# A change to a kernel

A Trainium2 kernel in raw Bass. Each change is traced through the code before it is run; then its result is given, and at the end why.

## The inputs

From the reference program:

~~~python
D_MODEL = 1024
BATCH = 1
SEQ = 256
DEPTH = 1
D_MIX = D_MODEL
D_NSA = D_MIX // 2
D_CONV = D_MIX - D_NSA
HEAD_DIM = 64
N_HEADS = D_NSA // HEAD_DIM
N_KV = 2
REP = N_HEADS // N_KV
KV_W = N_KV * HEAD_DIM
N_GATES = 3 * N_HEADS
D_IN = D_NSA + 6 * KV_W + N_GATES + 3 * D_CONV
L_CMP = 32
S_CMP = 16
L_SLC = 64
N_SEL = 16
WINDOW = 512
Q_BLOCK = 128
CMP_HIDDEN = 256
CONV_W = 3
D_FF = 2816
N_BUCKETS = 32
MAX_DIST = 128
RMS_EPS = 1e-6
NEG = -1e30
FORCE_BONUS = 1e4
N_META = 16
CONV_CH = 512
CONV_KERNEL = 31
RWKV_WIDTH = 512
RWKV_HEAD = 64
RWKV_HEADS = RWKV_WIDTH // RWKV_HEAD
RANK_W = 64
RANK_A = 64
RANK_G = 128
N_BRANCH = 2
SHIFT_TOTAL = 3 * RWKV_WIDTH + RANK_W + RANK_A + RANK_G
IN_SPLITS = [CONV_CH, 2 * CONV_CH, 2 * CONV_CH + SHIFT_TOTAL]
IN_TOTAL = 2 * CONV_CH + SHIFT_TOTAL + N_BRANCH * D_MODEL
RWKV_SPLITS = [RWKV_WIDTH, 2 * RWKV_WIDTH, 3 * RWKV_WIDTH, 3 * RWKV_WIDTH + RANK_W, 3 * RWKV_WIDTH + RANK_W + RANK_A]
PEER_HEADS = 8
PEER_NKEYS = 128
def setup_inputs(seed=0):
    out = dict(first_inputs(seed))
    for name, value in second_inputs(seed + 1).items():
        if name != "x":
            out[name + "_2"] = value
    return out
def setup_inputs(seed=0):
    import zlib
    import numpy as np
    out = dict(_drawn_inputs(seed))
    spreads = {}
    factors = {'g_mix_2': 6.993,
     'conv_b_2': 64.0,
     'conv_ln_g_2': 64.0,
     'conv_ln_b_2': 64.0,
     'w_up_2': 64.0,
     'a0_2': 4.683,
     'a_up_2': 4.959,
     'k_k_2': 64.0,
     'k_a_2': 7.468,
     'gn_g_2': 64.0,
     'gn_b_2': 64.0,
     'g_ffn_2': 42.656,
     'g_final_2': 31.536,
     'conv_w_2': 3.877,
     'w_conv_out_2': 3.268,
     'w0_2': 6.573,
     'w_q_2': 5.719,
     'sub_keys_2': 5.628,
     'expert_u_2': 6.911,
     'expert_v_2': 5.537}
    for name, (base, spread) in spreads.items():
        noise = np.random.default_rng([zlib.crc32(name.encode()), seed]).standard_normal(out[name].shape)
        drawn = base * np.exp(spread * noise) if base else spread * noise
        out[name] = jnp.asarray(drawn.astype(out[name].dtype))
    for name, factor in factors.items():
        out[name] = (out[name] * factor).astype(out[name].dtype)
    return out
~~~

## The kernel

This version passes the check below. Parts that the changes do not touch are left out, as marked.

~~~python
import numpy as np
import concourse.bass as bass
import concourse.mybir as mybir
from contextlib import ExitStack
P = 128
D = 1024
KD = D // P
TX = 256
N_META = 16
T2 = TX + N_META
TW = KD * P
RING = 3
BODY = 6
HD = 64
N_HEADS = 8
# ... lines 16 to 21 left out
EPS = 1e-6
SCALE = HD ** -0.5
Z1 = 24
# ... lines 25 to 45 left out
KEPT, N_KEPT = layout([
# ... lines 47 to 51 left out
FIRST, N_FIRST = layout([("ffn_conv", 3 * 2 * NF), ("pe", 32), ("gates", KD * 24), ("w2k", 256), ("w2v", 128),
                         ("onehot", 512), ("flip", P)])
SECOND, N_SECOND = layout([("conv_w", 4 * TAPS), ("wa_up", 512), ("g_up", 512), ("scanmask", T2)])
# ... lines 55 to 80 left out
def bass_transformer_pair(nc, x_t, meta_t, kept, first, second, rel, w1_in, w1_cmp, w1_out, w1_ffn,
                          w2_in, w2_mid, w2_out, w2_q, w2_sub, experts, out_t, bias_rows):
    with ExitStack() as ctx:
        def sb(name, shape, dt=F32):
            return ctx.enter_context(nc.sbuf_tensor(name, shape, dt))
        def sem(name):
            return ctx.enter_context(nc.semaphore(name))
        ring = sb("ring", [P, RING, TW])
        w_hi = sb("w_hi", [P, RING, TW], F32R)
        w_lo = sb("w_lo", [P, RING, TW], F32R)
        kept_sb = sb("kept_sb", [P, N_KEPT])
        hx = sb("hx", [P, KD, T2])
        x_hi = sb("x_hi", [P, KD, T2], F32R)
        x_lo = sb("x_lo", [P, KD, T2], F32R)
        h_hi = sb("h_hi", [P, 2, TX], F32R)
        h_lo = sb("h_lo", [P, 2, TX], F32R)
        sq = sb("sq", [P, KD, T2])
        rms = sb("rms", [P, T2])
        zeros = sb("zeros", [P, P])
        big = sb("big", [P, NE * TX])
        psum = ctx.enter_context(nc.psum_tensor("psum", [P, 8, 512], F32))
# ... lines 102 to 111 left out
        hx1 = hx[:, :, N_META:T2]
        first_sb = carve(NE * TX - N_SECOND - N_FIRST, N_FIRST)
        second_sb = carve(NE * TX - N_SECOND, N_SECOND)
        def colv(name, a=0, b=None):
            for part, sbuf in ((KEPT, kept_sb[:]), (FIRST, first_sb), (SECOND, second_sb)):
                if name in part:
                    o, w = part[name]
                    return sbuf[:, o + a:o + (w if b is None else b)]
        const = colv
# ... lines 121 to 125 left out
        z1 = room(Z1, TX)
# ... lines 127 to 133 left out
        gates = room(2, 24)
        zbuf = room(2, REP, TX)
        zbuf_c = room(REP, N_CMP)
        red = room(3, 24)
# ... lines 138 to 143 left out
        brow = room(512)
# ... lines 145 to 149 left out
        param_loaded = sem("param_loaded")
        x_loaded = sem("x_loaded")
# ... lines 152 to 160 left out
        tile_landed = [sem(f"tile_landed{s}") for s in range(RING)]
# ... lines 162 to 165 left out
        coef_low = sem("coef_low")
        tiles_used = sem("tiles_used")
        dve_step = sem("dve_step")
        norm_squares = sem("norm_squares")
        norm_sums = sem("norm_sums")
# ... lines 171 to 178 stand in the diff
        brow_sum = sem("brow_sum")
        brow_ready = sem("brow_ready")
        brow_stored = sem("brow_stored")
        bias_loaded = sem("bias_loaded")
        bias_turned = sem("bias_turned")
# ... lines 184 to 287 left out
        meta_loaded = sem("meta_loaded")
# ... lines 289 to 372 left out
        B_IN1, B_CMP, B_OUT1, B_FFN = base[:4]
        B_IN2, B_MID, B_OUT2, B_Q, B_SUB, B_EXP = base[4:]
        def trip(v, i=None, per=BODY):
            return v if i is None else i * per + v
        N_TILES = B_EXP + 2 * NE
        def split_high(act, n, i=None):
            act.wait_ge(tile_landed[n % RING], trip(16 * (n // RING + 1), i, 16 * BODY // RING))
            if n >= RING:
                act.wait_ge(tiles_used, trip(n - RING + 1, i))
            act.activation(w_hi[:, n % RING, :], ring[:, n % RING, :], ACT.Copy).then_inc(high_ready, 1)
        def low_wait(eng, n, i=None):
            if n % RING == 2:
                eng.wait_ge(low_ready2, trip(n // RING + 1, i, BODY // RING))
            else:
                eng.wait_ge(low_ready, trip(n // RING * 2 + n % RING + 1, i, BODY // RING * 2))
        def split_low(eng, n, i=None, slots=(0, 1), per=BODY):
            if n % RING in slots:
                eng.wait_ge(high_ready, trip(n + 1, i, per))
                eng.tensor_tensor(w_lo[:, n % RING, :], ring[:, n % RING, :], w_hi[:, n % RING, :].bitcast(F32),
                                  ALU.subtract).then_inc(low_ready2 if n % RING == 2 else low_ready, 1)
# ... lines 393 to 399 stand in the diff
            "p (a b) -> p a b", a=2)
        branch_in = lambda q: conv_y[:, 2 * q:2 * q + 2, N_META:T2] if q < 2 else mid[:, 2 * q - 4:2 * q - 2, :]
        def pieces(b, count, eng, body):
            trips = count // BODY
            if trips > 1:
                with eng.Fori(0, trips) as i:
                    for k in range(BODY):
                        body(k, i)
            for k in range(trips * BODY if trips > 1 else 0, count):
                body(k, None)
# ... lines 410 to 420 stand in the diff
                sp.dma_start(ring[:, n % RING, :], src[t]).then_inc(tile_landed[n % RING], 16)
# ... lines 422 to 428 stand in the diff
                trips = (count - t0) // BODY
                if trips > 1:
                    with sp.Fori(0, trips) as i:
                        for k in range(BODY):
                            load_tile(src, b + t0 + k, i * BODY + (t0 + k), i)
# ... lines 434 to 436 left out
            sp.wait_ge(norm_out, 9)
            sp.dma_start(out_t, sq[:, :, 0:TX]).then_inc(out_stored, 16)
            sp.wait_ge(out_stored, 16)
        @block.gpsimd
        def _(pool):
            pool.memset(zeros[:], 0.0).then_inc(zeros_ready, 1)
            pool.wait_ge(zeros_ready, 1)
            pool.memset(oh_tab[32:33, :], NEG).then_inc(neg_row, 1)
            pool.wait_ge(brow_ready, 1)
            pool.dma_start(bias_rows, brow[0:N_HEADS, :]).then_inc(brow_stored, 16)
            pool.wait_ge(brow_stored, 16)
            rows = bias_rows.tensor
            pool.dma_start(bias_up, bass.AP(tensor=rows, offset=0, ap=[[1, P], [512, N_HEADS], [1, 3 * P]])).then_inc(bias_loaded, 16)
            def pool_splits(n0, n1):
                n0 += (2 - n0) % RING
                count = (n1 - n0 + RING - 1) // RING
                trips = count // 2
                if trips > 1:
                    with pool.Fori(0, trips) as i:
                        for k in range(2):
                            split_low(pool, n0 + RING * k, i, (2,))
                for k in range(2 * trips if trips > 1 else 0, count):
                    split_low(pool, n0 + RING * k, None, (2,))
            pool_splits(0, B_IN2 + 2)
            pool.wait_ge(norm_out, 8)
            pool.memset(z2[:, :, 0:1], 0.0).then_inc(pads_zeroed, 1)
            pool.memset(glu[:, :, 0:TAPS - 1], 0.0).then_inc(pads_zeroed, 1)
            pool_splits(B_IN2 + 2, B_MID + 10)
            pool.wait_ge(k_formed, 1)
            pool.wait_ge(cexp_ready, 4)
            pool.tensor_tensor(kappa_end, k_new, e_end, ALU.mult).then_inc(kappa_ready, 1)
            pool.tensor_tensor(kappa, k_new, e_neg, ALU.mult).then_inc(kappa_ready, 1)
# ... lines 469 to 494 left out
            def pick(n, i=None):
                at = 4 * n + 3 if i is None else i * 16 + (4 * n + 3)
                pool.tensor_copy(pick_now[:, n % 4, :].unsqueeze(2), chosen_t[:, 0:3:2, bass.ds(at, 1)]).then_inc(pick_copied, 1)
            def fourth(n, i=None):
                pool.wait_ge(pick_copied, trip(n + 1, i, 4))
                pool.wait_ge(gates_done, trip(n + 1, i, 4))
# ... lines 501 to 510 left out
            pool_splits(B_V + 2, N_TILES)
        @block.tensor
        def _(pe):
            def norm_pe(n, width, bank):
                for k in range(KD):
                    pe.wait_ge(norm_squares, KD * n + k + 1)
                    mm = pe.matmul(psum[:, bank, 0:width], const("ones"), sq[:, k, 0:width],
                                   start=(k == 0), stop=(k == KD - 1))
                mm.then_inc(norm_sums, 1)
# ... lines 520 to 526 stand in the diff
                                       start=(n == 0), stop=(n == 3 * len(chunks) - 1))
                        n += 1
                return mm
            def zero_y():
                for m in range(4):
                    pe.matmul(psum[:, 4 + m, :], zeros[:], kept_sb[:, 0:512], start=True, stop=False, skip_group_check=True)
            def down(slot, par):
                for m in range(KD):
                    for w, h in ((w_hi, h_hi), (w_hi, h_lo), (w_lo, h_hi)):
# ... lines 536 to 557 stand in the diff
                for j in range(4):
                    slot = tile_split(pe, B_CMP + kv * 4 + j)
                    for r in range(4):
                        for n, (w, x) in enumerate(((w_hi, x_hi), (w_hi, x_lo), (w_lo, x_hi))):
                            mm = pe.matmul(psum[0:2 * N_CMP, kv, 0:2 * P], x[:, 4 * kv + j, r * 2 * N_CMP:(r + 1) * 2 * N_CMP],
                                           w[:, slot, 2 * r * P:2 * (r + 1) * P],
                                           start=(j + r + n == 0), stop=(j + r + n == 8))
                    mm.then_inc(tiles_used, 1)
            for b, zt in enumerate((ZVS, ZVW)):
                for kt in range(2):
                    mm = pe.transpose(psum[:, 4, (b * 2 + kt) * P:(b * 2 + kt + 1) * P],
                                      z1[:, zt, kt * P:(kt + 1) * P], const("ident"))
            mm.then_inc(vtok_sum, 1)
            pe.wait_ge(cmp_hid_ready, 2)
            for kv in range(2):
                for c in range(2):
                    mm = pe.transpose(psum[:, 2, (2 * kv + c) * 32:(2 * kv + c) * 32 + 2 * N_CMP],
                                      cmp_act[0:2 * N_CMP, kv, c * P:(c + 1) * P], const("ident")[0:2 * N_CMP, 0:2 * N_CMP])
            mm.then_inc(cmp_hid_sum, 1)
            pe.wait_ge(cmp_hid_ready, 3)
            for c in range(2):
                pe.matmul(psum[:, 5, 0:2 * N_CMP], colv("w2k", c * P, (c + 1) * P), cmp_hid[:, 0, c, :],
                          start=(c == 0), stop=(c == 1))
            for g in range(N_KV):
                for c in range(2):
                    mm = pe.matmul(psum[0:N_CMP, 5, 64 + g * HD:64 + (g + 1) * HD],
                                   cmp_hid[:, 1, c, g * N_CMP:(g + 1) * N_CMP], colv("w2v", c * HD, (c + 1) * HD),
# ... lines 585 to 591 stand in the diff
                          start=True, stop=True).then_inc(bias_turned, 1)
            batches = [0]
            def logits(gi):
                qt, g = gi // 2, gi % 2
                half = slice(g * HD, (g + 1) * HD)
                nk = P * (qt + 1)
                for b, kt in enumerate((ZKS, ZKW)):
                    if gi > 0:
                        pe.wait_ge(logits_ready, 3 * (gi - 1) + b + 1)
                    for i in range(REP):
                        mm = pe.matmul(psum[:, 2 * b + i // 2, (i % 2) * TX:(i % 2) * TX + nk],
                                       z1[half, ZQ + i, qt * P:(qt + 1) * P], z1[half, kt, 0:nk], start=True, stop=True)
# ... lines 604 to 621 left out
            def attend(gi):
# ... lines 623 to 632 left out
                else:
                    pe.wait_ge(brow_ready, 1)
                dst = psum[g * HD:(g + 1) * HD, 7, :]
                n = 0
                for b in range(2):
                    for kt in range(qt + 1):
                        pe.matmul(dst, v_tok[:, b, kt, g * HD:(g + 1) * HD], probs_t[:, gi % 2, n, :],
                                  start=(n == 0), stop=False)
# ... lines 641 to 648 stand in the diff
                if gi < 3:
                    logits(gi + 1)
                attend(gi)
            for m in range(KD):
                slot = tile_split(pe, B_OUT1 + m)
                if m >= 4:
                    pe.wait_ge(out1_ready, m - 3)
                project(slot, psum[:, m % 4, 0:TX], TX, first=None if m else X_MIX).then_inc(tiles_used, 1)
            norm_pe(1, TX, 4)
            norm_pe(2, TX, 0)
            pe.wait_ge(zeros_ready, 1)
            zero_y()
            def ffn_up(j, k0, i=None):
                for half in range(2):
                    slot = tile_split(pe, B_FFN + k0 + half, i)
# ... lines 664 to 668 left out
                    project(slot, psum[:, bank, 0:TX], TX, first=X_NORM2 if j + half == 0 else None).then_inc(tiles_used, 1)
            def ffn_down(j, k0, i=None):
                slot = tile_split(pe, B_FFN + k0, i)
                pe.wait_ge(hidden_low, j + 1 if i is None else i * 2 + (j + 1))
                return down(slot, j % 2)
            ffn_up(0, 0)
            with pe.Fori(0, (NF - 2) // 2) as i:
                for s in range(2):
                    ffn_up(s + 1, 2 + 3 * s, i)
                    ffn_down(s, 4 + 3 * s, i).then_inc(tiles_used, 1)
            ffn_up(NF - 1, 3 * NF - 4)
            ffn_down(NF - 2, 3 * NF - 2).then_inc(tiles_used, 1)
            ffn_down(NF - 1, 3 * NF - 1).then_inc(tiles_used, 1)
            norm_pe(3, TX, 0)
            norm_pe(4, T2, 7)
            def in2(k, i=None):
                slot = tile_split(pe, B_IN2 + k, i)
                pe.wait_ge(in2_copied, trip(k + 1, i))
                project(slot, psum[:, k % BODY, 0:T2], T2, first=X_NORM4 if k == 0 else None).then_inc(tiles_used, 1)
            pieces(B_IN2, 22, pe, in2)
            def output_gate(g, bank):
                slot = tile_split(pe, B_MID + g)
                project(slot, psum[:, bank, 0:TX], TX, t0=N_META).then_inc(tiles_used, 1)
# ... lines 692 to 721 left out
            for tg in range(3):
# ... lines 723 to 808 left out
                for c in range(nt // CH):
                    slot = 8 if tg and c == 0 else c
# ... lines 811 to 840 left out
            for m in range(KD):
                if m >= 4:
                    pe.wait_ge(merged_ready, m - 3)
                slot = tile_split(pe, B_MID + 16 + m)
                b0 = 2 * (m % 4)
                project(slot, psum[:, b0, 0:TX], TX, range(4), first=None if m else X_BRANCH)
                project(slot, psum[:, b0 + 1, 0:TX], TX, range(4, 8), first=None if m else X_BRANCH).then_inc(tiles_used, 1)
            for m in range(KD):
                slot = tile_split(pe, B_OUT2 + m)
                project(slot, psum[:, m, 0:TX], TX, first=None if m else X_MERGED).then_inc(tiles_used, 1)
            norm_pe(5, TX, 0)
            for m in range(16):
                slot = tile_split(pe, B_Q + m)
                if m >= 4:
                    pe.wait_ge(q_copied, m - 3)
                project(slot, psum[:, m % 4, 0:TX], TX, first=None if m else X_NORM5).then_inc(tiles_used, 1)
            for n in range(2):
                slot = tile_split(pe, B_SUB + n)
# ... lines 859 to 870 left out
                mm.then_inc(tiles_used, 1)
            pe.wait_ge(score_copied, 8)
            def expert_up(e, i=None):
                slot = tile_split(pe, B_EXP + e, i)
                pe.wait_ge(expert_act, trip(e + 1, i))
                project(slot, psum[:, e % BODY, 0:TX], TX).then_inc(tiles_used, 1)
# ... lines 877 to 894 left out
            def expert_down(e, i=None):
                slot = tile_split(pe, B_V + e, i)
                pe.wait_ge(coef_low, trip(e + 1, i))
                down(slot, e % 2).then_inc(tiles_used, 1)
# ... lines 899 to 902 left out
        def _(dve):
# ... lines 904 to 908 left out
            def norm_scale(n, width, bank, total=D, eps=EPS):
                dve.wait_ge(norm_sums, n + 1)
                dve.tensor_scalar(rms[:, 0:width], psum[:, bank, 0:width], 1.0 / total, eps,
                                  ALU.mult, ALU.add).then_inc(norm_mean, 1)
                dve.wait_ge(norm_root, n + 1)
                step(dve.reciprocal(rms[:, 0:width], rms[:, 0:width]))
            def norm_pre(n, src, width, bank, gain, done=norm_part):
                norm_scale(n, width, bank)
                for k in range(KD):
                    ins = dve.scalar_tensor_tensor(out=sq[:, k, 0:width], in0=src[:, k, :], scalar=colv(gain, k, k + 1),
                                                   in1=rms[:, 0:width], op0=ALU.mult, op1=ALU.mult)
                    if done is norm_part and k % 2:
                        ins.then_inc(norm_part, 1)
                if done is not norm_part:
                    ins.then_inc(done, 1)
            def low_x(s, src):
                for q in range(4):
# ... lines 926 to 928 left out
                    dve.tensor_tensor(x_lo[:, 2 * q:2 * q + 2, 0:w], x, x_hi[:, 2 * q:2 * q + 2, 0:w].bitcast(F32),
                                      ALU.subtract).then_inc(x_split, 1)
            def low_norm(s, width):
                low_x(s, lambda q: sq[:, 2 * q:2 * q + 2, 0:width])
            def norm_post(n, y, width, bank, gain):
                norm_scale(n, width, bank)
                step(dve.tensor_tensor(y, y, rms[:, 0:width].unsqueeze(1).to_broadcast([P, KD, width]), ALU.mult))
                for k in range(KD):
                    ins = dve.scalar_tensor_tensor(out=hx1[:, k, :], in0=y[:, k, :], scalar=colv(gain, k, k + 1),
# ... lines 938 to 961 stand in the diff
                        q = slice(half * HD, (half + 1) * HD)
                        src = z1[q, ZKC + 2 * kv + g, half * 16:half * 16 + 16 * N_CMP].rearrange("p (n r) -> p r n", r=16)
                        ins = dve.tensor_tensor(cmp_in[q, kv, :, g * N_CMP:(g + 1) * N_CMP], src,
                                                colv("pe", kv * 16, kv * 16 + 16)[q].unsqueeze(2).to_broadcast([HD, 16, N_CMP]),
                                                ALU.add)
            ins.then_inc(cmp_blocks, 1)
            low_x(X_CMP, cmp_quarter)
            for j in range(8):
                split_low(dve, B_CMP + j + 2)
# ... lines 971 to 976 left out
            def short_conv():
# ... lines 978 to 988 left out
                dve.tensor_tensor(mix[:, 4:8, :], mix[:, 4:8, :], z1[:, ZB:ZB + 4, :], ALU.mult).then_inc(conv_ready, 1)
            def logits_max(b, z, bias, bank_ap):
                step(dve.scalar_tensor_tensor(out=z, in0=bank_ap, scalar=SCALE, in1=bias, op0=ALU.mult, op1=ALU.add))
                step(dve.tensor_reduce(red[:, b, 0:REP], z, AX, ALU.max))
                dve.tensor_scalar(red[:, b, 4:8], red[:, b, 0:REP], -1.0, None, ALU.mult).then_inc(logits_ready, 1)
            def gated(b, z, branch, qt, g, n, mask=None):
                step(dve.reciprocal(red[:, b, 12:16], red[:, b, 8:12]))
                f = red[:, b, 16:20]
                step(dve.tensor_tensor(f, red[:, b, 12:16], gates[:, qt, branch * 8 + 4 * g:branch * 8 + 4 * g + 4], ALU.mult))
                if mask is not None:
                    step(dve.tensor_scalar(red[:, b, 20:24], f, mask, None, ALU.mult))
                    f = red[:, b, 20:24]
# ... lines 1001 to 1007 stand in the diff
                nk = P * (qt + 1)
                heads = slice(4 * g, 4 * g + 4)
                for b in range(2):
                    dve.wait_ge(logits_sum, 3 * gi + b + 1)
                    if gi > 0 and b == 0:
# ... lines 1013 to 1030 left out
            dve.sem_inc(ffn_conv_g, 2)
            dve.sem_inc(ffn_conv_u, 2)
            def ffn_dve(j, i=None):
# ... lines 1034 to 1059 left out
                dve.tensor_tensor(h_lo[:, par, :], ffn_h[:, par, :], h_hi[:, par, :].bitcast(F32), ALU.subtract).then_inc(hidden_low, 1)
# ... lines 1061 to 1066 left out
            dve.wait_ge(tiles_used, B_FFN + 3 * NF)
# ... lines 1068 to 1128 left out
            dve.tensor_tensor(chunks(e_end), chunks(cum)[:, :, CH - 1:CH].to_broadcast([P, 4 * NCH, CH]), chunks(cum),
                              ALU.subtract).then_inc(cums_ready, 1)
# ... lines 1131 to 1215 left out
            dve.tensor_tensor(conv_y, conv_y, rms[:].unsqueeze(1).to_broadcast([P, 4, T2]),
                              ALU.subtract).then_inc(cv_diff, 1)
            split_low(dve, B_MID + 10)
            dve.wait_ge(cv_sum, 2)
            dve.tensor_scalar(rms[:], psum[:, 7, 0:T2], 1.0 / 512, LN_EPS, ALU.mult, ALU.add).then_inc(cv_mean, 1)
# ... lines 1221 to 1239 left out
            dve.tensor_tensor(mid, gn_d[:, :, N_META:T2], gmul[:, :, N_META:T2], ALU.mult).then_inc(mid_ready, 1)
# ... lines 1241 to 1243 left out
            for m in range(KD):
                split_low(dve, B_MID + 16 + m + 2)
                b0 = 2 * (m % 4)
                dve.wait_ge(tiles_used, B_MID + 16 + m + 1)
# ... lines 1248 to 1252 left out
            for m in range(KD):
                split_low(dve, B_OUT2 + m + 2)
                dve.wait_ge(tiles_used, B_OUT2 + m + 1)
                dve.tensor_tensor(hx1[:, m, :], psum[:, m, 0:TX], hx1[:, m, :], ALU.add).then_inc(out2_added, 1)
# ... lines 1257 to 1294 left out
            for qt in range(2):
# ... lines 1296 to 1307 left out
                dve.tensor_tensor(pick_s, pick_s, soft[:, 0].unsqueeze(2).to_broadcast([P, 8, TOPK]),
                                  ALU.subtract).then_inc(pick_shift, 1)
# ... lines 1310 to 1342 left out
            def gated_acts(n, i=None):
                t0 = 4 * n if i is None else i * 16 + 4 * n
                dve.wait_ge(gates_done, trip(n + 3, i, 4))
# ... lines 1346 to 1348 left out
            dve.sem_inc(gates_used, 4)
# ... lines 1350 to 1358 left out
            def low_coef(e, i=None):
                dve.wait_ge(coef_high, trip(e + 1, i))
                dve.tensor_tensor(h_lo[:, e % 2, :], act_all[:, trip(e, i), :], h_hi[:, e % 2, :].bitcast(F32),
                                  ALU.subtract).then_inc(coef_low, 1)
# ... lines 1363 to 1370 left out
            dve.wait_ge(tiles_used, B_V + NE)
            for m in range(4):
                dve.tensor_tensor(hx1[:, 2 * m:2 * m + 2, :], psum[:, 4 + m, :].rearrange("p (a b) -> p a b", a=2),
                                  hx1[:, 2 * m:2 * m + 2, :], ALU.add).then_inc(out3_added, 1)
            norm_pre(6, hx1, TX, 0, "final", norm_out)
        @block.scalar
        def _(act):
            def norm_act(src, width, ready):
                for q in range(4):
                    ready(q)
                    act.activation(sq[:, 2 * q:2 * q + 2, 0:width], src[:, 2 * q:2 * q + 2], ACT.Square).then_inc(norm_squares, 2)
            def norm_root_act(n, width):
                act.wait_ge(norm_mean, n + 1)
                act.activation(rms[:, 0:width], rms[:, 0:width], ACT.Sqrt).then_inc(norm_root, 1)
            def high_x(s, src, ready=None):
                for q in range(4):
                    if ready is not None:
                        ready(q)
                    x = src(q)
# ... lines 1390 to 1409 stand in the diff
                for j in range(4):
                    split_high(act, B_CMP + 4 * kv + j + 2)
                act.wait_ge(tiles_used, B_CMP + 4 * (kv + 1))
                act.activation(cmp_act[0:2 * N_CMP, kv, :], psum[0:2 * N_CMP, kv, 0:2 * P],
                               ACT.Gelu_apprx_tanh).then_inc(cmp_hid_ready, 1)
            act.wait_ge(cmp_hid_sum, 1)
            act.activation(cmp_hid.rearrange("p a b c -> p (a b) c"), psum[:, 2, 0:P].rearrange("p (a b) -> p a b", a=4)[:, :, 0:2 * N_CMP],
                           ACT.Copy).then_inc(cmp_hid_ready, 1)
            for n in range(6):
                act.wait_ge(bias_turned, n + 1)
                act.activation(bias_t.rearrange("p h k -> p (h k)")[:, n * 512:(n + 1) * 512], psum[:, BIAS_BANKS[n], :],
                               ACT.Copy).then_inc(bias_ready, 1)
# ... lines 1422 to 1427 left out
            for gi in range(4):
# ... lines 1429 to 1437 left out
                for n in range(2 * (qt + 1) + 1):
                    rows = N_CMP if n == 2 * (qt + 1) else P
                    act.wait_ge(turned, batches[0] + 1)
                    act.activation(probs_t[0:rows, gi % 2, n, :], psum[0:rows, 5 + batches[0] % 2, :],
                                   ACT.Copy).then_inc(turned_copied, 1)
# ... lines 1443 to 1445 left out
                act.activation(mix[half, 0:REP, qt * P:(qt + 1) * P],
                               psum[half, 7, :].rearrange("p (a b) -> p a b", a=REP), ACT.Copy).then_inc(heads_ready, 1)
            act.wait_ge(heads_ready, 4)
            act.wait_ge(conv_ready, 1)
            high_x(X_MIX, lambda q: mix[:, 2 * q:2 * q + 2, :])
            for m in range(KD):
                split_high(act, B_OUT1 + m + 2)
                act.wait_ge(tiles_used, B_OUT1 + m + 1)
                act.activation(sq[:, m, 0:TX], psum[:, m % 4, 0:TX], ACT.Square).then_inc(norm_squares, 1)
                act.activation(y1[:, m, :], psum[:, m % 4, 0:TX], ACT.Copy).then_inc(out1_ready, 1)
# ... lines 1456 to 1462 stand in the diff
                par = j % 2
                act.wait_ge(ffn_taps, trips(2, j + 1))
                for half in range(2):
                    split_high(act, B_FFN + (3 * j + 1 if j else 2) + half, i)
                    act.wait_ge(tiles_used, trips(BODY, B_FFN + (3 * j + half if j else half + 1)))
                    act.activation(ffn_c[:, par, half, :], psum[:, 2 * par + half, 0:TX], ACT.Copy,
                                   scale=taps[:, par, 3 * half + 2:3 * half + 3]).then_inc(ffn_scaled, 1)
                act.wait_ge(ffn_conv_g, trips(2, j + 3))
                act.activation(ffn_g[:, par, :], ffn_c[:, par, 0, :], ACT.Gelu_apprx_tanh).then_inc(ffn_gelu, 1)
                if j > 0:
                    split_high(act, B_FFN + 3 * j + 3, i)
                act.wait_ge(ffn_whole, trips(2, j + 1))
                act.activation(h_hi[:, par, :], ffn_h[:, par, :], ACT.Copy).then_inc(hidden_high, 1)
            ffn_act(0)
            with act.Fori(0, (NF - 2) // 2) as i:
                ffn_act(1, i)
                ffn_act(2, i)
            ffn_act(NF - 1)
            split_high(act, B_FFN + 3 * NF + 1)
            norm_act(y1, TX, lambda q: act.wait_ge(ffn_copied, q + 1))
            norm_root_act(3, TX)
# ... lines 1484 to 1490 stand in the diff
                split_high(act, B_IN2 + k + 2, i)
                act.wait_ge(tiles_used, trip(B_IN2 + k + 1, i))
                act.activation(z2[:, trip(k, i), 1:T2 + 1], psum[:, k % BODY, 0:T2], ACT.Copy).then_inc(in2_copied, 1)
            with act.Fori(0, 2) as i:
                for k in range(BODY):
                    in2(k, i)
            act.wait_ge(in2_copied, BODY + 12)
            act.activation(z2[:, 4:8, 1:T2 + 1], z2[:, 4:8, 1:T2 + 1], ACT.Sigmoid).then_inc(glu_sig, 1)
# ... lines 1499 to 1501 left out
            for g in range(8):
                split_high(act, B_MID + g + 2)
                act.wait_ge(tiles_used, B_MID + g + 1)
                act.activation(gate_z[:, g, :], psum[:, (22 + g) % BODY, 0:TX], ACT.Sigmoid).then_inc(in2_copied, 1)
            act.wait_ge(shifted, 1)
            act.activation(z2[0:HD, 20, 1:T2 + 1], z2[0:HD, 20, 1:T2 + 1], ACT.Tanh).then_inc(lowrank_ready, 1)
            act.activation(z2[:, 21, 1:T2 + 1], z2[:, 21, 1:T2 + 1], ACT.Sigmoid).then_inc(lowrank_ready, 1)
            for n, (dst, b) in enumerate(((logdec, "w0"), (a_gate, "a0"))):
                for m in range(4):
                    act.wait_ge(up_sum, 4 * n + m + 1)
                    act.activation(dst[:, m, :], psum[:, 4 * n + m, 0:T2], ACT.Sigmoid,
                                   bias=colv(b, m, m + 1)).then_inc(up_ready, 1)
            act.wait_ge(kk_raw, 1)
            act.activation(sq4, kk, ACT.Square).then_inc(kk_squares, 1)
            for m in range(4):
                act.wait_ge(up_sum, 9 + m)
                act.activation(gmul[:, m, :], psum[:, m, 0:T2], ACT.Copy).then_inc(up_ready, 1)
# ... lines 1519 to 1522 left out
            act.activation(e_neg, cum, ACT.Exp, scale=-1.0).then_inc(cexp_ready, 1)
# ... lines 1524 to 1526 left out
            for tg in range(3):
                nt = min(P, T2 - tg * P)
                for n in range(4):
                    act.wait_ge(tm_sum, 4 * tg + n + 1)
                    act.activation(tm[0:nt, n, :], psum[0:nt, n, :], ACT.Copy).then_inc(tm_ready, 1)
                for hh in range(2):
                    u = 2 * tg + hh
                    def power(k, bank, dst):
                        act.wait_ge(pow_sum, 5 * u + k)
                        act.activation(gram[0:nt, dst, :, 0:nt], by_head(psum[0:nt, bank, :])[:, :, 0:nt],
                                       ACT.Copy).then_inc(pow_ready, 1)
                    act.wait_ge(mv_sum, u + 1)
                    act.activation(ycol[0:nt, :, 0:HD], tm[0:nt, 0, 4 * hh * HD:4 * (hh + 1) * HD].rearrange("p (h k) -> p h k", h=4),
                                   ACT.Copy).then_inc(y_ready, 1)
                    act.activation(ycol[0:nt, :, HD:P], by_head(psum[0:nt, 1, :])[:, :, 0:HD], ACT.Copy).then_inc(y_ready, 1)
# ... lines 1542 to 1546 left out
                    if tg < 2:
                        for p in range(2):
                            act.wait_ge(fg_sum, 2 * u + p + 1)
                            act.activation(g_c[:, 2 * hh + p].rearrange("p a b -> p (a b)"), psum[:, (7, 3)[p], :],
                                           ACT.Copy).then_inc(g_ready, 1)
# ... lines 1552 to 1556 left out
            act.activation(rms[:], rms[:], ACT.Sqrt).then_inc(cv_root, 1)
            act.wait_ge(gn_mean, 1)
            act.activation(gn_s, gn_s, ACT.Sqrt).then_inc(gn_root, 1)
            for g in range(8, 16):
                if g >= 10:
                    split_high(act, B_MID + g + 2)
                act.wait_ge(tiles_used, B_MID + g + 1)
                act.activation(gate_z[:, g, :], psum[:, g % 4, 0:TX], ACT.Sigmoid).then_inc(gate_sig, 1)
            act.wait_ge(cv_scaled, 1)
            for m in range(4):
                act.activation(conv_y[:, m, :], conv_y[:, m, :], ACT.Silu, scale=colv("ln_g", m, m + 1),
                               bias=colv("ln_b", m, m + 1)).then_inc(cv_out, 1)
            act.wait_ge(cv_out, 4)
            act.wait_ge(mid_ready, 1)
            high_x(X_BRANCH, branch_in)
            for m in range(KD):
                split_high(act, B_MID + 16 + m + 2)
            act.wait_ge(tiles_used, B_MID + 3 * KD)
            high_x(X_MERGED, lambda q: merged[:, 2 * q:2 * q + 2, :], lambda q: act.wait_ge(merged_ready, 2 * q + 2))
            for m in range(KD):
# ... lines 1577 to 1583 stand in the diff
                act.activation(query[:, m, :], psum[:, m % 4, 0:TX], ACT.Copy).then_inc(q_copied, 1)
            for n in range(2):
                split_high(act, B_SUB + n + 2)
                for qt in range(2):
                    for b in range(2):
                        if qt + b == 2:
                            act.wait_ge(tiles_used, B_SUB + n + 1)
                        else:
                            act.wait_ge(score_sum, 3 * n + 2 * qt + b + 1)
                        act.activation(score[:, qt, 8 * n + 4 * b:8 * n + 4 * b + 4, :].rearrange("p a b -> p (a b)"),
                                       psum[:, 4 * qt + b, :], ACT.Copy).then_inc(score_copied, 1)
            act.sem_inc(expert_act, BODY)
            def expert(e, i=None):
                split_high(act, B_EXP + e + 2, i)
                act.wait_ge(tiles_used, trip(B_EXP + e + 1, i))
                act.activation(act_all[:, trip(e, i), :], psum[:, e % BODY, 0:TX], ACT.Gelu).then_inc(expert_act, 1)
# ... lines 1600 to 1617 left out
            act.sem_inc(gates_done, 2)
# ... lines 1619 to 1624 left out
            def first_keys(n, i=None):
                act.wait_ge(off_ready, trip(n + 1, i, 4))
                act.wait_ge(gates_done, trip(n + 1, i, 4))
                for t in range(2):
                    at = 4 * n + t if i is None else i * 16 + (4 * n + t)
                    ins = act.activation(hot_1[:, n % 2, t, :], off_1[:, n % 4, t, :].bitcast(F32), ACT.Relu,
                                         scale=chosen_t[:, 1, bass.ds(at, 1)], bias=chosen_t[:, 0, bass.ds(at, 1)])
# ... lines 1632 to 1642 left out
            def high_coef(e, i=None, first=False):
                if not first:
                    act.wait_ge(tiles_used, trip(B_V + e - 1, i))
                act.activation(h_hi[:, e % 2, :], act_all[:, trip(e, i), :], ACT.Copy).then_inc(coef_high, 1)
# ... lines 1647 to 1655 left out
            norm_act(hx1, TX, lambda q: act.wait_ge(out3_added, q + 1))
            norm_root_act(6, TX)
def kernel(**inputs):
# ... lines 1659 to 1678 left out
    w1_in = tiles(np.concatenate(heads + pairs + [w[:, kv0 + 4 * HD:gate0], w[:, gate0 + 24:]], 1))
# ... lines 1680 to 1706 left out
    kept, first, second = (np.concatenate([columns[name] for name in part], 1) for part in (KEPT, FIRST, SECOND))
# ... lines 1708 to 1731 left out
~~~

## The check

Each version is built for the chip and then run in the instruction-level simulator with its race detector on. The run must end, and the outputs must be finite and agree with the reference within bounds. A version can fail by a data race, a semaphore race, a deadlock, NaN or inf, wrong values, a read of memory that it has not written, or a refusal by the build. The simulator fills memory that was never written with NaN and refuses most reads of bytes that still belong to an earlier tile. The race detector takes semaphore waits and drains, with what follows from them, as order. Queue order serves between TensorE's matmuls and transposes, except in the row-tile case below; on another engine it does not order a compute instruction's write after an earlier compute instruction's read, whatever the distance. It also counts as data races, when nothing orders them, two engines on one PSUM bank and 32-partition quadrant, reads included; two matmuls from different row tiles of one tiling mode into one bank and quadrant; and two Pool instructions in which different Q7 cores both read or both write the same 16 partitions, the cores being counted from each operand's start partition. A wait on an engine's compute instruction covers its earlier compute instructions. Most reads of SBUF or PSUM bytes last written under another tensor's name are refused, padding included.

## Change 1, to the kernel above

~~~diff
--- before.py
+++ after.py
@@ -171,8 +171,12 @@
         norm_mean = sem("norm_mean")
         norm_root = sem("norm_root")
         norm_out = sem("norm_out")
-        in1_even = sem("in1_even")
-        in1_odd = sem("in1_odd")
+        columns_loaded = sem("columns_loaded")
+        first_high = sem("first_high")
+        first_low = sem("first_low")
+        in1_copied = sem("in1_copied")
+        gates_scaled = sem("gates_scaled")
+        root_copied = sem("root_copied")
         gates_sum = sem("gates_sum")
         gates_ready = sem("gates_ready")
         neg_row = sem("neg_row")
@@ -393,7 +397,7 @@
         def tile_split(pe, n, i=None):
             low_wait(pe, n, i)
             return n % RING
-        X_NORM0, X_CMP, X_MIX, X_NORM2, X_NORM4, X_BRANCH, X_MERGED, X_NORM5 = range(8)
+        X_CMP, X_MIX, X_NORM2, X_NORM4, X_BRANCH, X_MERGED, X_NORM5 = range(7)
         B_V = B_EXP + NE
         CMP_ROWS = 4 * 2 * N_CMP
         cmp_quarter = lambda q: cmp_in.rearrange("p a b c -> p (a b c)")[:, 2 * q * CMP_ROWS:2 * (q + 1) * CMP_ROWS].rearrange(
@@ -410,11 +414,17 @@
         block = ctx.enter_context(nc.Block())
         @block.sync
         def _(sp):
-            sp.dma_start(hx1, x_t).then_inc(x_loaded, 16)
-            sp.dma_start(hx[:, :, 0:N_META], meta_t).then_inc(meta_loaded, 16)
-            sp.dma_start(kept_sb[:], kept).then_inc(param_loaded, 16)
+            columns_at = KEPT["mix_pre"][0]
+            sp.dma_start(hx1[:, 0:4, :], x_t[:, 0:4, :]).then_inc(x_loaded, 16)
+            sp.dma_start(kept_sb[:, columns_at:N_KEPT], kept[:, columns_at:N_KEPT]).then_inc(columns_loaded, 16)
+            sp.dma_start(ring[:, 0, :], w1_in[0]).then_inc(tile_landed[0], 16)
+            sp.dma_start(hx1[:, 4:8, :], x_t[:, 4:8, :]).then_inc(x_loaded, 16)
+            sp.dma_start(ring[:, 1, :], w1_in[1]).then_inc(tile_landed[1], 16)
+            sp.dma_start(kept_sb[:, 0:columns_at], kept[:, 0:columns_at]).then_inc(param_loaded, 16)
+            sp.dma_start(ring[:, 2, :], w1_in[2]).then_inc(tile_landed[2], 16)
             sp.dma_start(first_sb, first).then_inc(first_loaded, 16)
             sp.dma_start(oh_tab[0:32, :], rel).then_inc(rel_loaded, 16)
+            sp.dma_start(hx[:, :, 0:N_META], meta_t).then_inc(meta_loaded, 16)
             def load_tile(src, n, t, i=None):
                 if n >= RING:
                     low_wait(sp, n - RING, i)
@@ -422,7 +432,7 @@
             for (src, count), b in zip(stream, base):
                 t0 = 0
                 if b == 0:
-                    for t in range(BODY):
+                    for t in range(RING, BODY):
                         load_tile(src, t, t)
                     sp.dma_start(second_sb, second).then_inc(second_loaded, 16)
                     t0 = BODY
@@ -520,7 +530,9 @@
             def project(slot, dst, width, chunks=range(KD), t0=0, first=None):
                 n = 0
                 for k in chunks:
-                    if first is not None:
+                    if first == "first":
+                        pe.wait_ge(first_low, k + 1)
+                    elif first is not None:
                         pe.wait_ge(x_split, 4 * first + k // 2 + 1)
                     for w, x in ((w_hi, x_hi), (w_hi, x_lo), (w_lo, x_hi)):
                         mm = pe.matmul(dst, w[:, slot, k * P:(k + 1) * P], x[:, k, t0:t0 + width],
@@ -536,22 +548,32 @@
                         mm = pe.matmul(psum[:, 4 + m // 2, (m % 2) * TX:(m % 2 + 1) * TX], w[:, slot, m * P:(m + 1) * P],
                                        h[:, par, :], start=False, stop=False, skip_group_check=True)
                 return mm
+            def in1(k, i=None):
+                slot = tile_split(pe, B_IN1 + k, i)
+                pe.wait_ge(in1_copied, trip(k + 1, i))
+                project(slot, psum[:, k % BODY, 0:TX], TX, first="first" if k == 0 and i is None else None).then_inc(tiles_used, 1)
+            in1(0)
+            in1(1)
             pe.wait_ge(param_loaded, 16)
+            norm_pe(0, TX, 6)
+            in1(2)
             pe.wait_ge(first_loaded, 16)
             pe.wait_ge(rel_loaded, 16)
             pe.wait_ge(neg_row, 1)
             pe.matmul(psum[0:N_HEADS, 7, :], oh_tab[0:33, :], const("onehot")[0:33, :],
                       start=True, stop=True).then_inc(brow_sum, 1)
-            norm_pe(0, TX, 6)
-            with pe.Fori(0, Z1 // BODY) as i:
-                for k in range(BODY):
-                    slot = tile_split(pe, B_IN1 + k, i)
-                    pe.wait_ge((in1_even, in1_odd)[k % 2], i * 3 + (k // 2 + 1))
-                    project(slot, psum[:, k, 0:TX], TX, first=None if k else X_NORM0).then_inc(tiles_used, 1)
+            for k in range(3, BODY):
+                in1(k)
+            with pe.Fori(0, Z1 // BODY - 1) as i:
+                for k in range(BODY, 2 * BODY):
+                    in1(k, i)
+            pe.wait_ge(gates_scaled, 1)
             for qt in range(2):
                 for k in range(KD):
-                    mm = pe.matmul(psum[:, 6, qt * 24:(qt + 1) * 24], sq[:, k, qt * P:(qt + 1) * P],
-                                   colv("gates", k * 24, (k + 1) * 24), start=(k == 0), stop=(k == KD - 1))
+                    pe.matmul(psum[:, 6, qt * 24:(qt + 1) * 24], hx1[:, k, qt * P:(qt + 1) * P],
+                              colv("gates", k * 24, (k + 1) * 24), start=(k == 0), stop=(k == KD - 1))
+                mm = pe.matmul(psum[:, 6, 48 + qt:49 + qt], rms[0:1, qt * P:(qt + 1) * P], const("ones")[0:1, 0:1],
+                               start=True, stop=True)
             mm.then_inc(gates_sum, 1)
             pe.wait_ge(x_split, 4 * X_CMP + 4)
             for kv in range(2):
@@ -585,7 +607,7 @@
                                    start=(c == 0), stop=(c == 1))
             mm.then_inc(cmp_sum, 1)
             pe.wait_ge(bias_loaded, 16)
-            pe.wait_ge(gates_ready, 1)
+            pe.wait_ge(gates_ready, 2)
             pe.wait_ge(brow_ready, 1)
             for n in range(6):
                 pe.matmul(psum[:, BIAS_BANKS[n], :], const("flip"), bias_up.rearrange("p h k -> p (h k)")[:, n * 512:(n + 1) * 512],
@@ -641,8 +663,7 @@
                         n += 1
                 pe.matmul(dst, v_cmp[0:N_CMP, g * HD:(g + 1) * HD], probs_t[0:N_CMP, gi % 2, n, :],
                           start=False, stop=True).then_inc(heads_sum, 1)
-            pe.wait_ge(in1_even, 3 + Z1 // 2)
-            pe.wait_ge(in1_odd, 3 + Z1 // 2)
+            pe.wait_ge(in1_copied, BODY + Z1)
             pe.wait_ge(bias_ready, 6)
             logits(0)
             for gi in range(4):
@@ -938,24 +959,33 @@
                                                    in1=hx1[:, k, :], op0=ALU.mult, op1=ALU.add)
                     if k % 2:
                         ins.then_inc(norm_out, 1)
-            dve.wait_ge(brow_sum, 1)
-            dve.tensor_copy(brow[0:N_HEADS, :], psum[0:N_HEADS, 7, :]).then_inc(brow_ready, 1)
-            dve.wait_ge(param_loaded, 16)
-            dve.wait_ge(x_loaded, 16)
-            split_low(dve, 0)
+            dve.wait_ge(columns_loaded, 16)
+            for k in range(KD):
+                if k == 4:
+                    split_low(dve, 0)
+                dve.wait_ge(first_high, k + 1)
+                dve.scalar_tensor_tensor(out=x_lo[:, k, 0:TX], in0=hx1[:, k, :], scalar=colv("mix_pre", k, k + 1),
+                                         in1=x_hi[:, k, 0:TX].bitcast(F32), op0=ALU.mult, op1=ALU.subtract).then_inc(first_low, 1)
             split_low(dve, 1)
-            norm_pre(0, hx1, TX, 6, "mix_pre")
-            low_norm(X_NORM0, TX)
-            dve.sem_inc(in1_even, 3)
-            with dve.Fori(0, Z1 // BODY) as i:
-                for k in range(BODY):
-                    split_low(dve, B_IN1 + k + 2, i)
-                    if k % 2 == 0:
-                        dve.wait_ge(tiles_used, i * BODY + (B_IN1 + k + 1))
-                        dve.tensor_copy(z1[:, i * BODY + k, :], psum[:, k, 0:TX]).then_inc(in1_even, 1)
+            dve.sem_inc(in1_copied, BODY)
+            norm_scale(0, TX, 6)
             dve.wait_ge(first_loaded, 16)
-            dve.wait_ge(in1_odd, 3 + Z1 // 2)
-            dve.wait_ge(in1_even, 3 + Z1 // 2)
+            gate_w = colv("gates").rearrange("p (a b) -> p a b", a=KD)
+            dve.tensor_tensor(gate_w, gate_w, colv("mix_pre").unsqueeze(2).to_broadcast([P, KD, 24]),
+                              ALU.mult).then_inc(gates_scaled, 1)
+            def in1(k, i=None):
+                split_low(dve, B_IN1 + k + 2, i)
+                dve.wait_ge(tiles_used, trip(B_IN1 + k + 1, i))
+                dve.tensor_tensor(z1[:, trip(k, i), :], psum[:, k % BODY, 0:TX], rms[:, 0:TX], ALU.mult).then_inc(in1_copied, 1)
+            for k in range(BODY):
+                in1(k)
+                if k == 2:
+                    dve.wait_ge(brow_sum, 1)
+                    dve.tensor_copy(brow[0:N_HEADS, :], psum[0:N_HEADS, 7, :]).then_inc(brow_ready, 1)
+            with dve.Fori(0, Z1 // BODY - 1) as i:
+                for k in range(BODY, 2 * BODY):
+                    in1(k, i)
+            dve.wait_ge(in1_copied, BODY + Z1)
             for kv in range(2):
                 for g in range(N_KV):
                     for half in range(2):
@@ -1001,7 +1031,7 @@
                 dve.tensor_tensor(z, z, f.unsqueeze(2).to_broadcast([P, REP, n]), ALU.mult).then_inc(probs_ready, 1)
             short_conv()
             dve.wait_ge(bias_ready, 6)
-            dve.wait_ge(gates_ready, 1)
+            dve.wait_ge(gates_ready, 2)
             turns = 0
             for gi in range(4):
                 qt, g = gi // 2, gi % 2
@@ -1390,20 +1420,28 @@
                     act.activation(x_hi[:, 2 * q:2 * q + 2, 0:x.shape[2]], x, ACT.Copy).then_inc(high_part, 1)
             def high_norm(s, n, width):
                 high_x(s, lambda q: sq[:, 2 * q:2 * q + 2, 0:width], lambda q: act.wait_ge(norm_part, 4 * n + q + 1))
-            norm_act(hx1, TX, lambda q: act.wait_ge(x_loaded, 16))
-            split_high(act, 0)
+            act.wait_ge(columns_loaded, 16)
+            for k in range(KD):
+                if k % 4 == 0:
+                    act.wait_ge(x_loaded, 16 * (k // 4 + 1))
+                act.activation(x_hi[:, k, 0:TX], hx1[:, k, :], ACT.Copy, scale=colv("mix_pre", k, k + 1)).then_inc(first_high, 1)
+                if k == 3:
+                    split_high(act, 0)
             split_high(act, 1)
+            norm_act(hx1, TX, lambda q: act.wait_ge(x_loaded, 32))
+            split_high(act, 2)
             norm_root_act(0, TX)
-            high_norm(X_NORM0, 0, TX)
-            act.sem_inc(in1_odd, 3)
-            with act.Fori(0, Z1 // BODY) as i:
-                for k in range(BODY):
+            for k in range(1, BODY):
+                split_high(act, B_IN1 + k + 2)
+            with act.Fori(0, Z1 // BODY - 1) as i:
+                for k in range(BODY, 2 * BODY):
                     split_high(act, B_IN1 + k + 2, i)
-                    if k % 2:
-                        act.wait_ge(tiles_used, i * BODY + (B_IN1 + k + 1))
-                        act.activation(z1[:, i * BODY + k, :], psum[:, k, 0:TX], ACT.Copy).then_inc(in1_odd, 1)
             act.wait_ge(gates_sum, 1)
-            act.activation(gates, psum[:, 6, 0:48].rearrange("p (a b) -> p a b", a=2), ACT.Sigmoid).then_inc(gates_ready, 1)
+            act.activation(red[:, 0, 0:2], psum[:, 6, 48:50], ACT.Copy).then_inc(root_copied, 1)
+            act.wait_ge(root_copied, 1)
+            for qt in range(2):
+                act.activation(gates[:, qt, :], psum[:, 6, qt * 24:(qt + 1) * 24], ACT.Sigmoid,
+                               scale=red[:, 0, qt:qt + 1]).then_inc(gates_ready, 1)
             act.wait_ge(cmp_blocks, 1)
             high_x(X_CMP, cmp_quarter)
             for kv in range(2):
@@ -1456,7 +1494,7 @@
             norm_root_act(1, TX)
             norm_act(hx1, TX, lambda q: act.wait_ge(norm_out, q + 1))
             norm_root_act(2, TX)
-            high_norm(X_NORM2, 1, TX)
+            high_norm(X_NORM2, 0, TX)
             def ffn_act(j, i=None):
                 def trips(per, v):
                     return v if i is None else i * per + v
@@ -1484,7 +1522,7 @@
             act.wait_ge(meta_loaded, 16)
             norm_act(hx[:, :, :], T2, lambda q: act.wait_ge(norm_out, 4 + q + 1))
             norm_root_act(4, T2)
-            high_norm(X_NORM4, 2, T2)
+            high_norm(X_NORM4, 1, T2)
             act.wait_ge(pads_zeroed, 2)
             act.sem_inc(in2_copied, BODY)
             def in2(k, i=None):
@@ -1577,7 +1615,7 @@
                 split_high(act, B_OUT2 + m + 2)
             norm_act(hx1, TX, lambda q: act.wait_ge(out2_added, 2 * q + 2))
             norm_root_act(5, TX)
-            high_norm(X_NORM5, 3, TX)
+            high_norm(X_NORM5, 2, TX)
             for m in range(16):
                 split_high(act, B_Q + m + 2)
                 act.wait_ge(tiles_used, B_Q + m + 1)
~~~

### Trace

1. Hunks in order.
- Semaphores: `in1_even`/`in1_odd` go; `columns_loaded`, `first_high`, `first_low`, `in1_copied`, `gates_scaled`, `root_copied` arrive.
- `X_*` constants: `X_NORM0` goes, the rest shift down by one.
- Sync queue: x comes in two halves on `x_loaded`, `kept` in two parts, ring tiles 0 to 2 are loaded directly, meta comes later; `load_tile` starts at `RING`.
- `project`: a "first" mode that waits on `first_low`.
- PE: `in1` unrolled for k = 0 to 5, `norm_pe(0)` after `in1(1)`, the brow matmul after `in1(2)`, a loop of 3 trips, gates from `hx1`, root columns 48 and 49 of bank 6.
- PE waits: `gates_ready` 2 and `in1_copied` 30.
- DVE: `x_lo` from raw x, scaling of `gate_w`, copies from PSUM multiplied by `rms`, the brow copy moved after `in1(2)`.
- DVE wait: `gates_ready` 2.
- ACT: `x_hi` from raw x, `split_high` unrolled, gates scaled by `red`.
- ACT `high_norm` indices 0, 1, 2.

2. Renumbering. `norm_part` is incremented only inside `norm_pre` with the default `done`. Norm 0 no longer calls `norm_pre`, so norms 2, 4 and 5 become the first, second and third producers, four increments each. `high_norm(X_NORM2, 0, TX)`, `(X_NORM4, 1, T2)` and `(X_NORM5, 2, TX)` match that. `X_CMP` = 0 makes the PE wait for `x_split` 4, which is the first group that `low_x` now produces. Line 926 onward of `low_x` is left out, but its index follows the same `s`. Consistent.

3. Sync loads. Tiles 0, 1, 2 each add 16 to their own `tile_landed`. `load_tile(src, 3, 3)` begins with `low_wait(sp, 0)`, so tile 0 has been split before slot 0 is overwritten.
Two DMAs now add to `x_loaded`: `hx1[:, 0:4, :]` and `hx1[:, 4:8, :]`, with no wait between them. ACT reads chunk 0 after `x_loaded` ≥ 16. Can that 16 come from the wrong DMA? The Trainium skill's DMA page says that when two DMAs in flight share a semaphore, partial engine completions of the later one can fill the count of the earlier. So the wait at 16 does not strictly prove the first half landed. Whether the detector reports it depends on how it models one queue's DMAs. Kept as a possible fault. The later wait for 32 is sound, since both full counts are needed.

4. `kept` in two parts. DVE and ACT wait for `columns_loaded` before `mix_pre`. DVE lost its wait on `param_loaded`; PE waits for `param_loaded` before `norm_pe(0)`, and DVE reaches later constants through `norm_sums`, ACT through `norm_mean`. Closed. The layout lines 47 to 51 are left out, so the exact column split is not visible.

5. First operands. ACT, for k = 0 to 3, writes `x_hi[:, k]` and adds `first_high`; then `split_high(act, 0)` gives `high_ready` 1. DVE waits `first_high` 1 to 4, then `split_low(dve, 0)` meets `high_ready` 1. ACT goes on with k = 4 to 7 and `split_high(act, 1)`. DVE finishes `first_low` 8, `split_low(dve, 1)`, then `sem_inc(in1_copied, 6)`. No cycle here. PE runs `in1(0)` with `low_ready` 1, `in1_copied` ≥ 1 and `first_low` 1 to 8; `in1(1)` with `low_ready` 2. `tiles_used` becomes 2.

6. Norm 0. ACT runs `norm_act` (`norm_squares` 8), then `split_high(act, 2)`: tile 2 landed, and n = 2 is below `RING`, so no `tiles_used` wait; `high_ready` = 3. PE does `norm_pe(0, TX, 6)`, giving `norm_sums` 1. DVE runs `norm_scale`, ACT `norm_root_act`, DVE the reciprocal. All can run.

7. PE `in1(2)`. `tile_split(pe, 2)` calls `low_wait(pe, 2)`; 2 % 3 == 2, so it is `low_ready2` ≥ 1. Who increments `low_ready2`? `split_low` does so only for slot 2. DVE's calls use the default `slots=(0, 1)`: `in1(0)` on DVE calls `split_low(dve, 2)`, which emits nothing. The only caller with `(2,)` is `pool_splits`.

8. When does Pool reach `pool_splits(0, B_IN2 + 2)`? The Pool block is printed without a gap up to that call: memset of `zeros`, memset of row 32 of `oh_tab`, then `pool.wait_ge(brow_ready, 1)`, the `bias_rows` DMA, its wait, the `bias_up` DMA, and only then the splits. The diff leaves this block untouched. So tile 2's low half waits for `brow_ready` 1.

9. Who sets `brow_ready`? DVE's `tensor_copy(brow..., psum[0:N_HEADS, 7, :]).then_inc(brow_ready, 1)`, placed after `in1(k)` at `k == 2`. Before it, DVE `in1(2)` waits `tiles_used` ≥ `B_IN1 + 3` = 3, and the copy itself waits `brow_sum` 1. `tiles_used` 3 comes from PE `in1(2)`. `brow_sum` comes from the PE matmul into bank 7, which the PE queue issues after `in1(2)`.

10. The ring of waits: PE `in1(2)` needs `low_ready2` 1, which comes from Pool; Pool needs `brow_ready` 1 from DVE; DVE needs `tiles_used` 3 and `brow_sum` 1 from PE, both at or after `in1(2)`. Values at the stop: `tiles_used` 2, `low_ready2` 0, `brow_ready` 0, `brow_sum` 0. Could another path break it? PE's partial reordering pulls only weight loads forward, not a matmul past a blocked one, and no other instruction printed adds to these semaphores before. Before the change the brow matmul preceded the projection loop, and DVE copied it at its very start, so Pool was released before tile 2 was needed. The cycle holds on every schedule.

11. Remaining places, briefly. `in1_copied`: 6 seeded, k = 6 waits 7, which is tile 0 copied from bank 0; last k = 11 with i = 2 waits 24; the final 30 = 6 + 24. ACT splits tiles 2, 3 to 7, then 8 to 25; DVE's calls cover the same, before `B_CMP + 2` = 26. Bank 6 is rewritten for gates after `gates_scaled`, which follows DVE's read of that bank. Matmul `rms[0:1, ...]` against `ones[0:1, 0:1]` gives each token's reciprocal root in a [128, 1] column. `x_hi` is rewritten for `X_CMP` only after `gates_sum`, hence after every `in1`. These close.

12. Weighing. The shared `x_loaded` is a possible semaphore fault. The wait cycle among PE, Pool and DVE is certain and stops the kernel in the third tile of the first projection. Expected: a deadlock, with PE waiting on `low_ready2`, Pool on `brow_ready` and DVE on `tiles_used`.

Verdict before the run: it deadlocks (chance of passing: 3 in 100).

### Result

The version deadlocked.

~~~text
DeadlockException: Deadlock detected!
simulate(): machine quiescent with 12 timeline(s) still parked — deadlock:
  Core 0: PE waits for PL, PL waits for DVE, DVE waits for PE.
  The program has branches, so an instruction said to be still to come may never run.
  Core 0: PE is stuck at I-846 (EventSemaphore, just before kernel.py:538): low_ready2 (Sem107) is 0 and must be >= 1. PL I-595 (TensorTensor, kernel.py:395) would add 1, but comes 6 instructions after I-582, where PL is stuck; 7 more instructions would add to it.
  Core 0: PL is stuck at I-582 (DMACopy, kernel.py:456): brow_ready (Sem136) is 0 and must be >= 1. DVE I-5334 (TensorCopy, kernel.py:984) would add 1, but comes 1 instruction after I-5332, where DVE is stuck.
  Core 0: DVE is stuck at I-5332 (TensorTensor, kernel.py:979): tiles_used (Sem119) is 2 and must be >= 3. PE I-870 (Matmult, kernel.py:538) would add 1, 
~~~

## Trying a fix

Step 10 found this ring: PE waits for `low_ready2` 1, PL for `brow_ready` 1, DVE for `tiles_used` 3, still 2. The last line is cut after I-870. Pool must split tile 2 before waiting for `brow_ready`; this keeps the brow matmul after `in1(2)`.

~~~diff
--- before.py
+++ after.py
@@ -453,4 +453,5 @@
             pool.wait_ge(zeros_ready, 1)
             pool.memset(oh_tab[32:33, :], NEG).then_inc(neg_row, 1)
+            split_low(pool, 2, None, (2,))
             pool.wait_ge(brow_ready, 1)
             pool.dma_start(bias_rows, brow[0:N_HEADS, :]).then_inc(brow_stored, 16)
@@ -468,5 +469,5 @@
                 for k in range(2 * trips if trips > 1 else 0, count):
                     split_low(pool, n0 + RING * k, None, (2,))
-            pool_splits(0, B_IN2 + 2)
+            pool_splits(RING, B_IN2 + 2)
             pool.wait_ge(norm_out, 8)
             pool.memset(z2[:, :, 0:1], 0.0).then_inc(pads_zeroed, 1)
~~~

Tile 2 needs only `high_ready` 3, which ACT reaches before any brow work, so PE passes `in1(2)` and DVE then releases Pool. `pool_splits(RING, ...)` starts at tile 5, so no tile is split twice. The deadlock should go. Step 3's possible fault may now show: the wait for `x_loaded` 16 has a second DMA's increment in flight. That possible semaphore race weighs heavily against passing. Chance of passing: 22 in 100.

The patched version failed with a data race.

~~~text
RaceCondition: Serialization hazard (Pool instruction with Q7 core 0 writing SBUF partitions 32-47 then Pool instruction with Q7 core 2 writing SBUF partitions 32-47): the earlier instruction is Pool instruction #6 and engine Pool is only synchronized with Pool instructions through #5 when the current instruction issues; two Q7 cores both reading, or both writing, the same 16 SBUF partitions at the same time can corrupt data and hang the Pool engine (seen on trn2 hardware). Make the Pool engine wait for the earlier instruction's completion before it issues the current one.
Earlier instruction:
I-580 :  PL Memset wait:S[zeros_ready]>=1 out=[dt.float32@big_set+1075579:[[32768, 1], [1, 8]]] mode=Const constant=4048155338  update:S[neg_row]++1
Current instruction:
[cut]
~~~

### A second try, on top of the first

The first fault is gone: Pool now issues the split of tile 2, but the first patch fell short. I-580 is the memset of `oh_tab[32:33, :]`. Its cores are counted from partition 32, so core 0 writes partitions 32-47; the current instruction, cut in the message but likely the split of tile 2 over all partitions, has core 2 write them. Formerly `brow_ready` ordered the two, because PE waits for `neg_row` before the brow matmul. Moving the split ahead of that wait removed the order, and `high_ready` says nothing of Pool. A wait for `neg_row` 1 before the split restores it and adds no ring. Step 3's doubt is met too: each half of x gets its own semaphore, so neither wait can count the other DMA.

~~~diff
--- before.py
+++ after.py
@@ -150,4 +150,5 @@
         param_loaded = sem("param_loaded")
         x_loaded = sem("x_loaded")
+        x_rest_loaded = sem("x_rest_loaded")
         first_loaded = sem("first_loaded")
         second_loaded = sem("second_loaded")
@@ -419,5 +420,5 @@
             sp.dma_start(kept_sb[:, columns_at:N_KEPT], kept[:, columns_at:N_KEPT]).then_inc(columns_loaded, 16)
             sp.dma_start(ring[:, 0, :], w1_in[0]).then_inc(tile_landed[0], 16)
-            sp.dma_start(hx1[:, 4:8, :], x_t[:, 4:8, :]).then_inc(x_loaded, 16)
+            sp.dma_start(hx1[:, 4:8, :], x_t[:, 4:8, :]).then_inc(x_rest_loaded, 16)
             sp.dma_start(ring[:, 1, :], w1_in[1]).then_inc(tile_landed[1], 16)
             sp.dma_start(kept_sb[:, 0:columns_at], kept[:, 0:columns_at]).then_inc(param_loaded, 16)
@@ -453,4 +454,5 @@
             pool.wait_ge(zeros_ready, 1)
             pool.memset(oh_tab[32:33, :], NEG).then_inc(neg_row, 1)
+            pool.wait_ge(neg_row, 1)
             split_low(pool, 2, None, (2,))
             pool.wait_ge(brow_ready, 1)
@@ -1425,10 +1427,10 @@
             for k in range(KD):
                 if k % 4 == 0:
-                    act.wait_ge(x_loaded, 16 * (k // 4 + 1))
+                    act.wait_ge((x_loaded, x_rest_loaded)[k // 4], 16)
                 act.activation(x_hi[:, k, 0:TX], hx1[:, k, :], ACT.Copy, scale=colv("mix_pre", k, k + 1)).then_inc(first_high, 1)
                 if k == 3:
                     split_high(act, 0)
             split_high(act, 1)
-            norm_act(hx1, TX, lambda q: act.wait_ge(x_loaded, 32))
+            norm_act(hx1, TX, lambda q: act.wait_ge(x_rest_loaded, 16))
             split_high(act, 2)
             norm_root_act(0, TX)
~~~

`neg_row` comes from Pool's own memset, which waits only for `zeros_ready`, so the new wait always ends and covers I-580. ACT waits for both halves of x, 16 on each semaphore, before `norm_act`; DVE follows through `first_high`. Remaining risks are one more semaphore, a left-out wait for `x_loaded` above 16, which is unlikely, and a later fault in the gates, the reused `rms` or a left-out user of `sq`. None shows in the printed lines. Chance of passing: 77 in 100.

The patched version passed the check.

The passing run confirms that the split of tile 2 ahead of the `brow_ready` wait, with the wait for `neg_row` before it, removes the deadlock and the data race; the patched version was not run on a chip. Both are cures. Pool gives up only the overlap of its memset with that split. The separate semaphore for the second half of x was not tested alone, and no run reported a fault on `x_loaded`. By the code, issuing the brow matmul and its copy before `in1(2)` would also break the ring; that was not run.

## Why change 1 failed

Two rules decide the case. The first comes from the code: waits of different queues, here PE, Pool and DVE, must not form a cycle. In the original kernel the brow matmul preceded the projection loop, and DVE copied `brow` first. The Trainium skill's hang page lists unsatisfiable semaphore waits as a cause of kernel hangs, so a chip would hang likewise (not run).

The second showed after the first patch: Pool's queue order does not order its Q7 cores against each other. The Trainium skill's GPSIMD page says that nothing synchronises the cores between consecutive instructions except an instruction's own implementation. Until then the `brow_ready` wait had covered the memset through PE's wait for `neg_row`.

The trace in hindsight. Steps 7 to 10 decided it, and they hold. `brow_sum` 0 in step 10 follows from the code, though the message does not print it. Recounted, step 11's counts hold: 24 for the last loop wait, 30 at the end, and `split_high` up to 25. Step 4 named the left-out layout lines, and step 2 leaned on left-out `low_x` lines. Step 3's doubt about the shared `x_loaded` was not borne out: in the two runs that shared the semaphore ACT passed its waits for 16 and 32, and no semaphore race was reported.

To carry over. When a change moves a producer later on its queue, list every engine that waits for it and what that engine issues after that wait; here Pool's low split of tile 2 stood behind a wait whose producer had moved behind tile 2's own matmuls. When a repair moves an instruction ahead of a wait, list also what that wait ordered, such as an earlier instruction on the same Pool queue.
